# A change to a kernel

A Trainium2 kernel in Tile. Each change is traced through the code before it is run; then its result is given, and at the end why.

## The inputs

From the reference program:

~~~python
D_MODEL = 1024
BATCH = 1
SEQ = 1024
DEPTH = 1
GRID_W = 64
NA_WIDTH = D_MODEL // 2
NA_HEADS = 8
NA_HEAD_DIM = NA_WIDTH // NA_HEADS
WIN_ROWS_MAX = 8
WIN_COLS = 16
POOL_WIDTH = D_MODEL - NA_WIDTH
POOL_WINDOWS = (2, 4, 8, 16)
POOL_GROUPS = len(POOL_WINDOWS)
POOL_GROUP_DIM = POOL_WIDTH // POOL_GROUPS
MIX_WIDTH = NA_WIDTH + POOL_WIDTH
IN_WIDTH = 3 * NA_WIDTH + POOL_WIDTH
D_FF = -(-8 * D_MODEL // (3 * 256)) * 256
EPS = 1e-6
kernel_name = "hybrid_neighbourhood_attn_multiscale_pool_block"
_drawn_inputs = setup_inputs
def setup_inputs(seed: int = 0) -> dict:
    key = jax.random.key(seed)
    ks = jax.random.split(key, 14)
    f32 = jnp.float32
    nrm = lambda k, shape, fan_in: jax.random.normal(k, shape, f32) * fan_in ** -0.5
    gain = lambda k, shape: 1.0 + 0.02 * jax.random.normal(k, shape, f32)
    return {
        "x": jax.random.normal(ks[0], (BATCH, SEQ, D_MODEL), f32),
        "norm1_g": gain(ks[1], (DEPTH, D_MODEL)),
        "w_in": nrm(ks[2], (DEPTH, D_MODEL, IN_WIDTH), D_MODEL),
        "q_norm_g": gain(ks[3], (DEPTH, NA_HEAD_DIM)),
        "k_norm_g": gain(ks[4], (DEPTH, NA_HEAD_DIM)),
        "rpb": 0.1 * jax.random.normal(ks[5], (DEPTH, NA_HEADS, 2 * WIN_ROWS_MAX - 1, 2 * WIN_COLS - 1), f32),
        "w_pool": nrm(ks[6], (DEPTH, POOL_GROUPS, POOL_GROUP_DIM, POOL_GROUP_DIM), POOL_GROUP_DIM),
        "pool_scale": gain(ks[7], (DEPTH, POOL_WIDTH)),
        "w_out": nrm(ks[8], (DEPTH, MIX_WIDTH, D_MODEL), MIX_WIDTH),
        "norm2_g": gain(ks[9], (DEPTH, D_MODEL)),
        "w_gate": nrm(ks[10], (DEPTH, D_MODEL, D_FF), D_MODEL),
        "w_up": nrm(ks[11], (DEPTH, D_MODEL, D_FF), D_MODEL),
        "w_down": nrm(ks[12], (DEPTH, D_FF, D_MODEL), D_FF),
    }
def setup_inputs(seed=0):
    import zlib
    import numpy as np
    out = dict(_drawn_inputs(seed))
    spreads = {}
    factors = {'norm1_g': 4.401,
     'q_norm_g': 8.0,
     'k_norm_g': 8.0,
     'rpb': 17.868,
     'pool_scale': 4.978,
     'norm2_g': 12.57}
    for name, (base, spread) in spreads.items():
        noise = np.random.default_rng([zlib.crc32(name.encode()), seed]).standard_normal(out[name].shape)
        drawn = base * np.exp(spread * noise) if base else spread * noise
        out[name] = __import__('jax').numpy.asarray(drawn.astype(out[name].dtype))
    for name, factor in factors.items():
        out[name] = (out[name] * factor).astype(out[name].dtype)
    return out
~~~

## The kernel

This version passes the check below. Parts that the changes do not touch are left out, as marked.

~~~python
from contextlib import ExitStack
from functools import partial
import concourse.bass as bass
import concourse.tile as tile
from concourse import mybir
from concourse._compat import with_exitstack
from concourse.masks import make_identity
F32 = mybir.dt.float32
F32R = mybir.dt.float32r
AF = mybir.ActivationFunctionType
ALU = mybir.AluOpType
AX = mybir.AxisListType
PSUM = bass.MemoryType.PSUM
P = 128
DM = 1024
T = 1024
KC = DM // P
NT = T // P
NPAIR = 4
HD = 64
DFF = 2816
NFC = DFF // P
EPS = 1e-6
NEG = -1.0e30
BIG = 3.0e38
CG0 = [0, 1, 3, 4]
COLPAT = [0, 1, 1, 2]
RQ = [[0, 1], [0, 1, 2], [1, 2, 3], [2, 3]]
KE = 2
W0 = 42
KSS = 6
WARM = 17
CYC = [3, 3, 3, 4, 4, 4, 4, 4, 4, 4, 4, 5, 5, 5, 4, 4]
R0 = 22
FIRST = [3, 3, 4, 4, 4, 4, 4, 4, 4, 4, 4]
CYC3 = CYC
WCYC = [1] + [2] * 10 + [3]
POOL_W = [2, 4, 8, 16]
DGROUPS = [3, 4, 4]
NPF = NFC // 2
EARLY = 4
RING = 10
SLOTS = 45
LEADP = 3
@with_exitstack
def hybrid_block(ctx, tc, xT, xt, w1, wu, rpbx, wpool, wout, wgu, wd, g2, sm, out):
    nc = tc.nc
    cp = ctx.enter_context(tc.tile_pool(name="cp", bufs=1))
    dp = ctx.enter_context(tc.tile_pool(name="dp", bufs=1, space=bass.MemoryType.DRAM))
    yd = [dp.tile([P, T], F32, name=f"yd_{g}") for g in range(4)]
    sp = ctx.enter_context(tc.tile_pool(name="sp", bufs=SLOTS))
    tq_ = ExitStack()
    tq = tq_.enter_context(tc.tile_pool(name="tq", bufs=3))
    mmp = ctx.enter_context(tc.tile_pool(name="mmp", bufs=3, space=PSUM))
    stp = ctx.enter_context(tc.tile_pool(name="stp", bufs=4, space=PSUM))
    pop = ctx.enter_context(tc.tile_pool(name="pop", bufs=1, space=PSUM))
    def slot(dt, name, shape=None):
        return sp.tile(shape or [P, 1024], dt, tag="t4", name=name)
    def touch(a):
        nc.gpsimd.memset(a.bitcast(F32)[:, 0:1], 0.0)
    def bank(pool, name):
        return pool.tile([P, 512], F32, tag="b", name=name)
    sm_sb = cp.tile([P, 14], F32, name="sm_sb")
    g1_sb, psc_sb, gqk = sm_sb[:, 0:8], sm_sb[:, 8:12], sm_sb[:, 12:14]
    qscale = cp.tile([P, 1], F32, name="qscale")
    ident = cp.tile([P, P], F32, name="ident")
    make_identity(nc, ident)
    vx = cp.tile([P, NT], F32, name="vx")
    evx = cp.tile([P, NT], F32, name="evx")
    rstd = cp.tile([P, NT], F32, name="rstd")
    pin = pin_act = pin_dve = False
    def mm(*a, **k):
        i = nc.tensor.matmul(*a, **k)
        if pin:
            tc.keep_in_program_order(i)
    def tr(*a):
        i = nc.tensor.transpose(*a)
        if pin:
            tc.keep_in_program_order(i)
    def rsqrt(pool, y, v, n, nm):
        a = pool.tile([P, max(n, 16)], F32, name=f"rsq_{nm}", tag=f"rsq{n}")[:, :n]
        keep(nc.scalar.activation(a, v, AF.Ln))
        keep(nc.scalar.activation(y, a, AF.Exp, scale=-0.5))
        keepd(nc.vector.tensor_tensor(out=a, in0=y, in1=y, op=ALU.mult))
        keepd(nc.vector.scalar_tensor_tensor(out=a, in0=a, scalar=-0.5, in1=v, op0=ALU.mult, op1=ALU.mult))
        keepd(nc.vector.scalar_tensor_tensor(out=y, in0=a, scalar=1.5, in1=y, op0=ALU.add, op1=ALU.mult))
    def keep(i):
        if pin_act:
            tc.keep_in_program_order(i)
    def keepd(i):
        if pin_dve:
            tc.keep_in_program_order(i)
    def split(h, l, src):
        keep(nc.scalar.copy(h, src))
        keepd(nc.vector.tensor_tensor(out=l, in0=src, in1=h.bitcast(F32), op=ALU.subtract))
    raws = {}
    def fetch(key, src, shape, mk=None):
        name = "raw_" + "_".join(str(i) for i in key)
        raws[key] = mk(name) if mk else slot(F32, name, shape)
        nc.sync.dma_start(out=raws[key], in_=src)
    def cook(key, h, l):
        split(h, l, raws.pop(key))
    def mm3(ps, lh, ll, rh, rl, start, stop):
        mm(ps, lh, rh, start=start, stop=False)
        mm(ps, lh, rl, start=False, stop=False)
        mm(ps, ll, rh, start=False, stop=stop)
    xh, xl = [], []
    wp_h, wp_l = {}, {}
    def fetch_w1(p, kk):
        fetch(("w1", p, kk), w1[p, :, 2 * kk : 2 * kk + 2, :], [P, 2, 384])
    def fetch_first():
        w = slot(F32, "raw_w1_0_0", [P, 2, 384])
        x = slot(F32, "raw_x_0")
        raws["w1", 0, 0], raws["x", 0] = w, x
        nc.sync.dma_start(out=x[:, :512], in_=xT[0][:, :512])
        nc.sync.dma_start(out=w[:, 0], in_=w1[0, :, 0, :])
        nc.scalar.dma_start(out=sm_sb, in_=sm)
        nc.sync.dma_start(out=x[:, 512:], in_=xT[0][:, 512:])
        nc.sync.dma_start(out=w[:, 1], in_=w1[0, :, 1, :])
    def cook_w1_(p, kk):
# ... lines 121 to 125 left out
        if p == kk == 0:
            raw = raws.pop(("w1", 0, 0))
            yield
            split(hs[:, 0], ls[:, 0], raw[:, 0])
            yield
            split(hs[:, 1], ls[:, 1], raw[:, 1])
        else:
            cook(("w1", p, kk), hs, ls)
    def cook_w1(p, kk):
        for _ in cook_w1_(p, kk):
            pass
    def cook_x_(k):
        raw = raws.pop(("x", k))
        h = slot(F32R, f"xh_{k}")
        l = slot(F32R, f"xl_{k}")
        n = 512 if k == 0 else T
        for c in range(0, T, n):
            cs = slice(c, c + n)
            keep(nc.scalar.activation(h[:, cs], raw[:, cs], AF.Copy, scale=g1_sb[:, k : k + 1]))
            nc.vector.scalar_tensor_tensor(
                out=l[:, cs],
                in0=raw[:, cs],
                scalar=g1_sb[:, k : k + 1],
                in1=h[:, cs].bitcast(F32),
                op0=ALU.mult,
                op1=ALU.subtract,
            )
            yield
        xh.append(h)
        xl.append(l)
    def cook_x(k):
        for _ in cook_x_(k):
            pass
    kT, qT, vn, vs = {}, {}, {}, {}
    def proj_mm(p, t, ps, k):
        mm3(
            ps[:, :384],
            xh[k][:, t * P : t * P + P],
            xl[k][:, t * P : t * P + P],
            wp_h[p, k],
            wp_l[p, k],
            k == 0,
            k == KC - 1,
        )
    def proj_pass(p, t, ps, k, i):
        ts_ = slice(t * P, t * P + P)
        mm(
            ps[:, :384],
            (xl if i == 2 else xh)[k][:, ts_],
            (wp_l if i == 1 else wp_h)[p, k],
            start=k == 0 and i == 0,
            stop=k == KC - 1 and i == 2,
        )
    def proj_alloc(p):
        qh = slot(F32R, f"qh_{p}")
        ql = slot(F32R, f"ql_{p}")
        kh = slot(F32R, f"kh_{p}")
        kl = slot(F32R, f"kl_{p}")
        vnh = slot(F32R, f"vnh_{p}", [P, NT, P])
        vnl = slot(F32R, f"vnl_{p}", [P, NT, P])
        kT[p], qT[p], vn[p] = (kh, kl), (qh, ql), (vnh, vnl)
        for a in (qh, ql, kh, kl, vnh[:, 0], vnl[:, 0]):
            touch(a)
    qks = {}
    y8s = {}
    def proj_stats(p, tt, pss, mid=None):
        v8 = tq.tile([P, 8], F32, name=f"v8_{p}_{tt}", tag="v8")
        y8 = tq.tile([P, 8], F32, name=f"y8_{p}_{tt}", tag="y8")
        y8s[p, tt] = y8
        for i, ps in enumerate(pss):
            t = 2 * tt + i
            sq = tq.tile([P, 256], F32, name=f"sq_{p}_{t}", tag="sq", bufs=2)
            keep(nc.scalar.activation(sq, ps[:, :256], AF.Square))
            s4 = tq.tile([P, 4], F32, name=f"s4_{p}_{t}", tag="s4")
            keepd(
                nc.vector.tensor_reduce(
                    out=s4, in_=sq.rearrange("p (h d) -> p h d", d=HD), axis=AX.X, op=ALU.add
                )
            )
            keepd(
                nc.vector.tensor_scalar(
                    out=v8[:, 4 * i : 4 * i + 4],
                    in0=s4,
                    scalar1=1.0 / HD,
                    scalar2=evx[:, t : t + 1],
                    op0=ALU.mult,
                    op1=ALU.add,
                )
            )
        if mid:
            mid(p, 2 * tt, pss)
        rsqrt(tq, y8, v8, 8, f"q{p}_{tt}")
    def new_qn(p, t):
        return tq.tile([P, 256], F32, name=f"qn_{p}_{t}", tag="qn", bufs=5)
    def take(p, t, ps):
        qn = new_qn(p, t)
        nc.scalar.copy(qn, ps[:, :256])
        proj_vals(p, t, [ps])
        return qn
    def proj_norm(p, tt, pss):
        y8 = y8s.pop((p, tt))
        qk = []
        for i, ps in enumerate(pss):
            qn = new_qn(p, 2 * tt + i) if p == 0 else ps
            keepd(
                nc.vector.tensor_tensor(
                    out=qn.rearrange("p (h d) -> p h d", d=HD),
                    in0=ps[:, :256].rearrange("p (h d) -> p h d", d=HD),
                    in1=y8[:, 4 * i : 4 * i + 4].unsqueeze(2).to_broadcast([P, 4, HD]),
                    op=ALU.mult,
                )
            )
            qk.append(qn)
        qks[p, tt] = qk
    def proj_vals(p, t0, pss):
        vnh, vnl = vn[p]
        for t, ps in enumerate(pss, t0):
            keep(nc.scalar.activation(vnh[:, t, :], ps[:, 256:384], AF.Copy, scale=rstd[:, t : t + 1]))
            keepd(
                nc.vector.scalar_tensor_tensor(
                    out=vnl[:, t, :],
                    in0=ps[:, 256:384],
                    scalar=rstd[:, t : t + 1],
                    in1=vnh[:, t, :].bitcast(F32),
                    op0=ALU.mult,
                    op1=ALU.subtract,
                )
            )
    def proj_evac_a(p, tt, pss):
        proj_stats(p, tt, pss)
        proj_norm(p, tt, pss)
    def proj_evac_b(p, tt, pool=stp):
        (kh, kl), (qh, ql) = kT[p], qT[p]
        qk = qks.pop((p, tt))
        pt = bank(pool, f"qkt_{p}_{tt}")
        for s in range(2):
            for i in range(2):
                tr(
                    pt[:, s * 256 + i * P : s * 256 + i * P + P], qk[i][:, s * P : s * P + P], ident
                )
        c = slice(tt * 256, tt * 256 + 256)
        qo = [a.rearrange("p (h b q i) -> p h q b i", h=2, b=4, q=2)[:, tt // 2, tt % 2] for a in (qh, ql)]
        qi = pt[:, 0:256].rearrange("p (b i) -> p b i", b=4)
        keep(nc.scalar.activation(qo[0], qi, AF.Copy, scale=qscale))
        keepd(
            nc.vector.scalar_tensor_tensor(
                out=qo[1], in0=qi, scalar=qscale, in1=qo[0].bitcast(F32), op0=ALU.mult, op1=ALU.subtract
            )
        )
        split(kh[:, c], kl[:, c], pt[:, 256:512])
    def proj_shift(p):
        vs[p] = tuple(slot(F32R, f"vs{n}_{p}", [P, 2, 4, P]) for n in "hl")
        for nat, sh in zip(vn[p], vs[p]):
            n4 = nat.bitcast(F32).rearrange("p (r c) n -> p r c n", c=2)
            s4 = sh.bitcast(F32)
            nc.sync.dma_start(out=s4[0:96, 0], in_=n4[32:128, :, 0, :])
            nc.sync.dma_start(out=s4[96:128, 0], in_=n4[0:32, :, 1, :])
            nc.sync.dma_start(out=s4[0:32, 1], in_=n4[96:128, :, 0, :])
            nc.sync.dma_start(out=s4[32:128, 1], in_=n4[0:96, :, 1, :])
    mixf = {}
    wps = []
    def u_pool(up, hook):
        ones = up.tile([P, P], F32, name="ones", bufs=1)
        nc.gpsimd.memset(ones, 1.0)
        edge = up.tile([P, 4, 16], F32, name="edge", bufs=1)
        for g, w in enumerate(POOL_W):
            h = w // 2
            for t in range(h):
# ... lines 294 to 297 left out
        for half in range(2):
            ps = bank(stp, f"rb_{half}")
            dg = up.tile([P, 4, P], F32, name=f"dg_{half}", tag="dg", bufs=1)
            for i in range(4):
                t = 4 * half + i
                nc.vector.tensor_scalar(
                    out=dg[:, i], in0=ident, scalar1=rstd[:, t : t + 1], scalar2=None, op0=ALU.mult
                )
            mm(ps, ones, dg.rearrange("p i n -> p (i n)"), start=True, stop=True)
            nc.vector.tensor_copy(rb[:, half * 512 : half * 512 + 512], ps)
        us = {}
        def u_mm(g):
            wh, wl = wus[g]
            u = up.tile([P, T + 32], F32, name=f"u_{g}", tag="u")
            us[g] = u
            nc.gpsimd.memset(u[:, 0:16], 0.0)
            nc.gpsimd.memset(u[:, T + 16 : T + 32], 0.0)
            uv = u[:, 16 : 16 + T].rearrange("p (r k c e) -> p r c k e", r=4, k=4, c=8)
            rv = rb.rearrange("p (r c k e) -> p r c k e", r=4, c=8, k=4)
            for half in range(2):
                ps = bank(mmp, f"pu_{g}_{half}")
                hs = slice(half * 512, half * 512 + 512)
                for k in range(KC):
                    mm3(ps, wh[:, k], wl[:, k], xh[k][:, hs], xl[k][:, hs], k == 0, k == KC - 1)
                pv = ps.rearrange("p (r c k e) -> p r c k e", r=2, c=8, k=4)
                for i in range(2):
                    R = 2 * half + i
                    nc.vector.tensor_tensor(out=uv[:, R], in0=pv[:, i], in1=rv[:, R], op=ALU.mult)
                if g == half == 0:
                    hook()
        def u_win(g):
            u = us[g]
            w = POOL_W[g]
            hw = w // 2
            cur = u
            step = 1
            while step < w:
                nx = up.tile([P, T + 32], F32, name=f"pw_{g}_{step}", tag="pw")
                m = step // 2
                lo, hi = (1, T + 32) if step == 1 else (step, T + 32 - step)
                if step == 1:
                    a, c = cur[:, 0 : T + 31], cur[:, 1 : T + 32]
                else:
                    a, c = cur[:, lo - m : hi - m], cur[:, lo + m : hi + m]
                nc.vector.tensor_tensor(out=nx[:, lo:hi], in0=a, in1=c, op=ALU.add)
                cur = nx
                step *= 2
            o = 16
            nc.vector.tensor_tensor(
                out=cur[:, o : o + hw], in0=cur[:, o : o + hw], in1=edge[:, g, 0:hw], op=ALU.mult
            )
            if hw > 1:
                e0 = o + T - hw + 1
                nc.vector.tensor_tensor(
                    out=cur[:, e0 : e0 + hw - 1],
                    in0=cur[:, e0 : e0 + hw - 1],
                    in1=edge[:, g, 9 : 8 + hw],
                    op=ALU.mult,
                )
            d = slot(F32, f"d_{g}")
            dh = slot(F32R, f"dh_{g}")
            dl = slot(F32R, f"dl_{g}")
            nc.vector.scalar_tensor_tensor(
                out=d, in0=cur[:, o : o + T], scalar=1.0 / w, in1=u[:, o : o + T], op0=ALU.mult, op1=ALU.subtract
            )
            split(dh, dl, d)
            y = slot(F32, f"y_{g}")
            yv = y.rearrange("p (r c k e) -> p r k c e", r=4, c=8, k=4)
            wph, wpl = wps[0][:, g], wps[1][:, g]
            for half in range(2):
                ps = bank((stp, pop)[half], f"py_{g}_{half}")
                hs = slice(half * 512, half * 512 + 512)
                mm3(ps, wph, wpl, dh[:, hs], dl[:, hs], True, True)
                pv = ps.rearrange("p (r k c e) -> p r k c e", r=2, k=4, c=8)
                for i in range(2):
                    nc.scalar.activation(
                        yv[:, 2 * half + i], pv[:, i], AF.Copy, scale=psc_sb[:, g : g + 1]
                    )
            nc.sync.dma_start(out=yd[g], in_=y)
        for g in range(4):
# ... lines 378 to 380 left out
            if g < 3:
                cook_wu(g + 1)
            u_mm(g)
            if g:
                u_win(g - 1)
                cook_w1(1, g - 1)
        cook_w1(1, 3)
        return u_win
    wus = {}
    def fetch_wu(g):
        fetch(("wu", g), wu[g], [P, KC, P])
    def cook_wu(g):
        wus[g] = (slot(F32R, f"wuh_{g}", [P, KC, P]), slot(F32R, f"wul_{g}", [P, KC, P]))
        cook(("wu", g), *wus[g])
    su = ExitStack()
    up = su.enter_context(tc.tile_pool(name="up", bufs=2))
    fetch_first()
    warm = slot(F32R, "warm", [P, 256])
    nc.vector.memset(warm.bitcast(F32), 0.0)
    ps = bank(stp, "warm_ps")
    for _ in range(WARM):
        mm(ps[:, :256], warm[:, :P], warm, start=True, stop=True)
    for i in range(4):
# ... lines 404 to 406 left out
        fetch(("x", 2 * i + 1), xT[2 * i + 1], [P, T])
    for t in range(NT):
        fetch(("xt", t), xt[t], None)
    fetch_wu(0)
    fetch(("wp",), wpool, [P, 4, P])
    pin_act = True
    for i in range(4):
        if i:
            cook_w1(0, i)
            cook_x(2 * i)
        else:
            g = cook_w1_(0, 0)
            next(g)
            for _ in cook_x_(0):
                next(g, None)
        cook_x(2 * i + 1)
    ssx = cp.tile([P, NT], F32, name="ssx")
    for t in range(NT):
        raw = raws.pop(("xt", t))
        keep(nc.scalar.activation(raw, raw, AF.Square, accum_out=ssx[:, t : t + 1]))
    pin_act = False
    fetch_wu(1)
    proj_alloc(0)
    cook_wu(0)
    pj = [bank(pl, f"pj_0_{t}") for t, pl in enumerate((mmp, mmp, mmp, stp, stp, pop, stp, stp))]
    pin = True
    for k in range(KC):
        ts = range(8 if k < KE else 6)
        for h in ((0, 1, 2),) if k > 1 else ((0, 1), (2,)) if k else ((0,), (1,), (2,)):
            for t in ts:
                for i in h:
                    proj_pass(0, t, pj[t], k, i)
        if k == KSS:
            nc.vector.tensor_scalar(
                out=vx, in0=ssx, scalar1=1.0 / DM, scalar2=EPS, op0=ALU.mult, op1=ALU.add
            )
            nc.vector.tensor_scalar(out=evx, in0=vx, scalar1=EPS, scalar2=None, op0=ALU.mult)
            rsqrt(tq, rstd, vx, NT, "x")
            nc.vector.scalar_tensor_tensor(
                out=qscale, in0=gqk[:, 0:1], scalar=-(HD**-0.5), in1=gqk[:, 1:2], op0=ALU.mult, op1=ALU.mult
            )
    pin_act = pin_dve = True
    def pair(tt):
        pss = pj[2 * tt : 2 * tt + 2]
        proj_stats(0, tt, pss, proj_vals)
        proj_norm(0, tt, pss)
    def turn(tt):
        proj_evac_b(0, tt, (mmp, mmp, pop, stp)[tt])
    pair(0)
    pair(1)
    for k in range(KE, KC):
        proj_mm(0, 6, pj[6], k)
    turn(0)
    pair(2)
    for k in range(KE, KC):
        if k == 5:
            turn(1)
        proj_mm(0, 7, pj[7], k)
    turn(2)
    pair(3)
    pin = pin_act = pin_dve = False
    wp_hl = slot(F32R, "wp_hl", [P, 2, 4, P])
    wps += [wp_hl[:, 0], wp_hl[:, 1]]
    cook(("wp",), *wps)
    u_win = u_pool(up, lambda: turn(3))
    def attn_alloc(p):
        mf = slot(F32, f"mixf_{p}")
        mixf[p] = mf
        touch(mf)
        proj_shift(p)
    nbs = {}
    def load_bias(p, b):
        for H in range(2):
            if b == 2:
                nbs[p, 2, H] = nbs[p, 1, H]
                continue
            nb = ap.tile([P, 2, 384], F32, name=f"nb_{p}_{b}_{H}", tag="nb", bufs=4)
            nc.sync.dma_start(out=nb, in_=rpbx[p, COLPAT[b], :, H])
            nc.gpsimd.tensor_scalar(out=nb, in0=nb, scalar1=-1.0, scalar2=1.0, op0=ALU.mult, op1=ALU.mult)
            nbs[p, b, H] = nb
    blocks = [(p, b) for p in range(NPAIR) for b in range(4)]
    es = {}
    HH = [(H, j) for H in range(2) for j in range(2)]
    def scores(p, b):
        kv = [a.rearrange("p (r n) -> p r n", n=256) for a in kT[p]]
        qv = [a.rearrange("p (h b n) -> p h b n", h=2, b=4) for a in qT[p]]
        c0 = CG0[b] * 32
        pss = {(H, j): bank(stp, f"s_{p}_{b}_{H}_{j}") for H, j in HH}
        for H in range(2):
            for n, (x, y) in enumerate(((0, 0), (0, 1), (1, 0))):
                for j in range(2):
                    js = slice(64 * j, 64 * j + 64)
                    mm(
                        pss[H, j][:, :384],
                        qv[x][js, H, b],
                        kv[y][js, H : H + 3, c0 : c0 + P],
# ... lines 503 to 506 left out
        for H in range(2):
            sm = tp.tile([P, 2], F32, name=f"sm_{p}_{b}_{H}", tag="sm")
            r = tp.tile([P, 2], F32, name=f"r_{p}_{b}_{H}", tag="r")
            for j in range(2):
                e[H, j] = tp.tile([P, 384], F32, name=f"e_{p}_{b}_{H}_{j}", tag="e", bufs=8)
                m = tp.tile([P, 1], F32, name=f"m_{p}_{b}_{H}_{j}", tag="m", bufs=4)
                nc.vector.tensor_tensor_reduce(
                    out=e[H, j],
                    in0=pss[H, j][:, :384],
                    in1=nbs[p, b, H][:, j],
                    scale=1.0,
                    scalar=BIG,
                    op0=ALU.add,
                    op1=ALU.min,
                    accum_out=m,
                )
                nc.scalar.activation(
                    e[H, j], e[H, j], AF.Exp, bias=m, scale=-1.0, accum_out=sm[:, j : j + 1]
                )
            nc.vector.reciprocal(r, sm)
            for j in range(2):
                a = e[H, j]
                def norm(out, in0, s1):
                    nc.gpsimd.tensor_scalar(
                        out=out, in0=in0, scalar1=s1, scalar2=1.0, op0=ALU.mult, op1=ALU.mult
                    )
                rj = r[:, j : j + 1]
                if H == 0:
                    norm(a, a, rj)
                else:
                    norm(e[0, j][0:64, 256:384], a[0:64, 0:128], rj[0:64])
                    norm(a[:, 128:384], a[:, 128:384], rj)
    def transposes(p, b):
        e = es.pop((p, b))
        pts = [bank(stp, f"pt_{p}_{b}_{j}") for j in range(3)]
        for j in range(2):
            for i in range(5):
                src = e[0, j][:, i * P : i * P + P] if i < 3 else e[1, j][:, (i - 2) * P : (i - 1) * P]
                tr(pts[2][:, j * P : j * P + P] if i == 4 else pts[j][:, i * P : i * P + P], src, ident)
        for j in range(2):
            split(pthl[0][:, j, 0:512], pthl[1][:, j, 0:512], pts[j])
        split(
            pthl[0][:, :, 512:640], pthl[1][:, :, 512:640], pts[2][:, :256].rearrange("p (j i) -> p j i", j=2)
        )
    def values(p, b):
        po = bank(pop, f"po_{p}_{b}")
        pv = po.rearrange("p (j n) -> p j n", j=2)
        for R in range(4):
            base = [0, 2, 5, 8][R] * 64
            q0, nq = RQ[R][0] * 64, len(RQ[R]) * 64
            dst = pv[:, :, q0 : q0 + nq]
            if b == 0 or b == 3:
                vh, vl = (a[:, 2 * R + (b == 3), :] for a in vn[p])
            else:
                vh, vl = (a[:, b - 1, R, :] for a in vs[p])
            ph, pl = (a[:, :, base : base + nq] for a in pthl)
            mm(dst, vh, ph, start=R == 0, stop=False, skip_group_check=True)
            mm(dst, vh, pl, start=False, stop=False, skip_group_check=True)
            mm(dst, vl, ph, start=False, stop=R == 3, skip_group_check=True)
        mv = mixf[p].rearrange("p (q b i) -> p q b i", q=4, b=4)
        for j in range(2):
            pr = slice(64 * j, 64 * j + 64)
            nc.scalar.copy(mv[pr, :, b, :], pv[pr, j].rearrange("p (q i) -> p q i", q=4))
    def step(v, more):
        if v < len(blocks):
            if v % 4 == 0:
                attn_alloc(v // 4)
            scores(*blocks[v])
            if v + 1 < len(blocks):
                load_bias(*blocks[v + 1])
        if 1 < v <= len(blocks):
            values(*blocks[v - 2])
        more(4 * v)
        more(4 * v + 1)
        if 0 < v <= len(blocks):
            transposes(*blocks[v - 1])
        more(4 * v + 2)
        more(4 * v + 3)
    late = []
    def flush():
        while late:
            proj_evac_b(late.pop(), 3)
    def g_proj(p):
        proj_alloc(p)
        last = p + 1 == NPAIR
        qns = {}
        def finish(t, ps):
            qns[t] = take(p, t, ps)
            if t % 2:
                proj_evac_a(p, t // 2, [qns.pop(t - 1), qns.pop(t)])
                if t > 1:
                    proj_evac_b(p, t // 2 - 1)
        def together(ts, hook):
            pss = [bank(mmp, f"pj_{p}_{t}") for t in ts]
            for kk in range(4):
                for t, ps in zip(ts, pss):
                    for k in (2 * kk, 2 * kk + 1):
                        proj_mm(p, t, ps, k)
                        yield
                hook(kk)
            for t, ps in zip(ts, pss):
                finish(t, ps)
        yield from together((0, 1), lambda kk: flush() if kk == 2 else None)
        for t in range(2, NT - 3 * last):
            ps = bank(mmp, f"pj_{p}_{t}")
            for k in range(KC):
                proj_mm(p, t, ps, k)
                yield
            finish(t, ps)
            if last:
                if t == 2:
                    for g in range(4):
                        mixf[4 + g] = slot(F32, f"yr_{g}")
                        nc.sync.dma_start(out=mixf[4 + g], in_=yd[g])
            else:
                if t == 5:
                    fetch_w1(p + 1, 0)
                if t == 6:
                    cook_w1(p + 1, 0)
        if last:
            yield from together((5, 6, 7), first_wo)
        late.append(p)
        if p + 1 < NPAIR:
            for i in range(1, 4):
                fetch_w1(p + 1, i)
                cook_w1(p + 1, i)
    mix = {}
    def alloc_mix(cs, hfs=(0, 1)):
        if len(cs) == 2:
            for hf in hfs:
                for nm in range(2):
                    s_ = slot(F32R, f"mx_{cs[0]}_{hf}_{nm}", [P, 2, 512])
                    for i, c in enumerate(cs):
                        mix[c, hf, nm] = s_[:, i]
        else:
            for nm in range(2):
                s_ = slot(F32R, f"mx_{cs[0]}_{nm}")
                for hf in range(2):
                    mix[cs[0], hf, nm] = s_[:, 512 * hf : 512 * hf + 512]
    def split_mix(c, hf, eh=nc.scalar, el=nc.gpsimd):
        src = mixf[c][:, 512 * hf : 512 * hf + 512]
        h, l = mix[c, hf, 0], mix[c, hf, 1]
        if eh is nc.scalar:
            eh.copy(h, src)
        else:
            eh.tensor_copy(h, src)
        el.tensor_tensor(out=l, in0=src, in1=h.bitcast(F32), op=ALU.subtract)
    def first_mix(cs):
        alloc_mix(cs, (0,))
        split_mix(cs[0], 0, nc.gpsimd, nc.vector)
        split_mix(cs[1], 0, nc.scalar, nc.vector)
    def first_wo(kk):
        if kk == 0:
            fetch_wo(2, 0)
# ... lines 661 to 672 left out
    def fetch_wo(c2, nh):
        fetch(("wo", c2, nh), wout[c2, nh], [P, 2, 512])
    def cook_wo(c2, nh):
        ts_ = [slot(F32R, f"wo_{c2}_{nh}_{nm}", [P, 2, 512]) for nm in range(2)]
        raw = raws.pop(("wo", c2, nh))
        for i in range(2):
            split(ts_[0][:, i], ts_[1][:, i], raw[:, i])
        for i in range(2):
            for nm in range(2):
                wo[2 * c2 + i, nh, nm] = ts_[nm][:, i]
    def w_out(t, nh, cs, n):
        ps = bank(stp if n else mmp, f"pw_{t}_{nh}_{n}")
        ns = slice(nh * 512, nh * 512 + 512)
        ts_ = slice(t % 4 * P, t % 4 * P + P)
        hf = t // 4
        for i, c in enumerate(cs):
            mm3(
                ps,
# ... lines 691 to 696 left out
            )
            yield
        nc.vector.tensor_tensor(out=x2[t][:, ns], in0=ps, in1=x2[t][:, ns], op=ALU.add)
    six = (4, 5, 6, 7, 0, 1)
    eight = six + (2, 3)
    x2 = []
    def g_dense():
        for p in range(1, 4):
            yield from g_proj(p)
        for cs in ((4, 5), (6, 7), (0, 1)):
            alloc_mix(cs, (1,))
        x2.extend(slot(F32, f"x2_{t}") for t in range(4))
        for t in range(4):
            nc.sync.dma_start(out=x2[t], in_=xt[t])
        yield "wo"
        for c2 in (2, 3):
            fetch_wo(c2, 1)
        gs = [w_out(t, 0, six, 0) for t in range(3)]
        for i in range(len(six)):
            for g in gs:
                next(g)
                yield
        for g in gs:
            next(g, None)
        yield from w_out(3, 0, six, 0)
        cook_wo(2, 1)
        fetch_wo(0, 1)
# ... lines 724 to 728 left out
        for t in range(4):
            for i, _ in enumerate(w_out(t, 1, six, 0)):
                if i % 3 == 2 and t < 3:
                    split_mix(six[2 * t + i // 3], 1, nc.scalar, (nc.gpsimd, nc.vector)[i // 3])
                yield
            x2.append(slot(F32, f"x2_{4 + t}"))
            nc.sync.dma_start(out=x2[4 + t], in_=xt[4 + t])
            if t == 1:
# ... lines 737 to 742 left out
        for t in (4, 5):
            gs[t - 4] = w_out(t, 0, eight, 0)
            for _ in six:
                next(gs[t - 4])
                yield
        tail.extend(gs[:2])
    tail = []
    def run(n):
        for _ in range(n):
            if next(dense, "end") in ("wo", "end"):
                return True
        return False
    dense = g_dense()
    pin = True
    run(R0)
    u_win(3)
    su.close()
    sa = ExitStack()
    ap = sa.enter_context(tc.tile_pool(name="ap", bufs=1))
    tp = sa.enter_context(tc.tile_pool(name="tp", bufs=3))
    pthl = [ap.tile([P, 2, 640], F32R, name=f"pt_{h}") for h in "hl"]
    load_bias(0, 0)
    def more(u):
        if u < 11:
            run(FIRST[u])
        elif u < 43:
            run((CYC if u < 27 else CYC3)[(u - 11) % 16])
        elif u == 43:
            run(1000)
        elif u > W0:
            run(WCYC[min(u - W0 - 1, len(WCYC) - 1)])
    for v in range(len(blocks) + 1):
        if v % 4 == 3:
            flush()
        step(v, more)
    run(1000)
    values(*blocks[-1])
    pin = False
    sa.close()
    alloc_mix((3,))
    for hf in range(2):
        split_mix(3, hf)
    for t in range(4):
        for nh in range(2):
            for _ in w_out(t, nh, (2, 3), 1):
                pass
    for g in tail:
        for _ in g:
            pass
    tq_.close()
    sm2 = ctx.enter_context(tc.tile_pool(name="sm2", bufs=3))
    rg = ctx.enter_context(tc.tile_pool(name="rg", bufs=RING))
    x2d = [dp.tile([P, DM], F32, name=f"x2d_{t}") for t in range(NT)]
    gsd = [dp.tile([7, P, 512], F32, name=f"gsd_{f}") for f in range(NPF)]
    g2b = slot(F32, "g2b")
    nc.sync.dma_start(out=g2b, in_=g2.to_broadcast([P, DM]))
    junk = slot(F32, "junk")
    banks2 = (mmp, mmp, pop)
    nbk = 0
    ACTO = {}
    h2 = {}
    def act_op(o):
        ACTO[o] = [
            [slot(F32R, f"b{o}_{q}_{nm}", [P, 2, 512]) for nm in "hl"] for q in range(2)
        ]
    def turn_op(o, tt, srcs):
        nonlocal nbk
        ts_ = slice(tt % 2 * 256, tt % 2 * 256 + 256)
        for q in range(2):
            pt = bank(banks2[nbk % 3], f"ht_{o}_{tt}_{q}")
            nbk += 1
            for s in range(2):
                for i in range(2):
                    k = 2 * q + s
                    tr(
                        pt[:, s * 256 + i * P : s * 256 + i * P + P], srcs[i][:, k * P : k * P + P], ident
                    )
            hi, lo = ACTO[o][q]
            split(hi[:, :, ts_], lo[:, :, ts_], pt.rearrange("p (s n) -> p s n", s=2))
    def norm2(tt):
        v = sm2.tile([P, 16], F32, name=f"v2_{tt}", tag="v2")[:, :2]
        y = sm2.tile([P, 16], F32, name=f"y2_{tt}", tag="y2")[:, :2]
        for i in range(2):
            t = 2 * tt + i
            ss = sm2.tile([P, 16], F32, name=f"s2_{t}", tag="s2")[:, :1]
            nc.scalar.dma_start(out=x2d[t], in_=x2[t])
            nc.scalar.activation(junk, x2[t], AF.Square, accum_out=ss)
            nc.vector.tensor_scalar(
                out=v[:, i : i + 1], in0=ss, scalar1=1.0 / DM, scalar2=EPS, op0=ALU.mult, op1=ALU.add
            )
        rsqrt(sm2, y, v, 2, f"h{tt}")
        for i in range(2):
            t = 2 * tt + i
            h2[t] = x2[t]
            nc.vector.scalar_tensor_tensor(
                out=h2[t], in0=x2[t], scalar=y[:, i : i + 1], in1=g2b, op0=ALU.mult, op1=ALU.mult
            )
        if tt < 2:
# ... lines 841 to 845 left out
        for i in range(2):
            t = 2 * tt + i
            a, b_ = h2.pop(t - 4), h2.pop(t)
            a0, a1, b0, b1 = a[:, :512], a[:, 512:], b_[:, :512], b_[:, 512:]
            nc.vector.tensor_tensor(out=a0, in0=b0, in1=a0, op=ALU.subtract)
            nc.vector.tensor_tensor(out=t2[:, i], in0=b1, in1=a0, op=ALU.subtract)
            nc.gpsimd.tensor_tensor(out=b0, in0=b1, in1=b0, op=ALU.subtract)
            nc.gpsimd.tensor_tensor(out=a1, in0=a1, in1=t2[:, i], op=ALU.subtract)
            lows.append((a0, a1))
            highs.append((b0, b1))
        src = {
            "t2": [t2[:, 0], t2[:, 1]],
            "t3": [h[0] for h in highs],
# ... lines 859 to 861 left out
        }
        for o in src:
            turn_op(o, tt - 2, src[o])
    MF = [(m, f) for f in range(NPF) for m in range(2)]
    raww, sums, wop = {}, {}, {}
    def fetch_w(i):
        m, f = MF[i]
        raww[i] = []
        for j in range(2):
            r = slot(F32, f"raw_{'gu'[m]}_{f}_{j}", [P, 2, 512])
            nc.sync.dma_start(out=r, in_=wgu[m, f, j])
            raww[i].append(r)
        (r0, r1) = raww[i]
        sums[i] = {"11": r0[:, 0], "12": r1[:, 0], "22": r1[:, 1], "s3": r0[:, 1], "s4": r1[:, 0]}
    def sum_w(i):
        m, f = MF[i]
        r0, r1 = raww[i]
        sa = slot(F32, f"sa_{m}_{f}", [P, 2, 512])
        s1, s2 = sa[:, 0], sa[:, 1]
        tt = nc.gpsimd.tensor_tensor
        tt(out=s1, in0=r0[:, 1], in1=r1[:, 1], op=ALU.add)
        tt(out=s2, in0=s1, in1=r0[:, 0], op=ALU.subtract)
        tt(out=r0[:, 1], in0=r0[:, 0], in1=r0[:, 1], op=ALU.subtract)
        sums[i]["s1"], sums[i]["s2"] = s1, s2
    def cook_w(i, o):
        w = slot(F32R, f"w_{i}_{o}", [P, 2, 512])
        wop[i, o] = w
        if o == "s4":
            x = sums[i]["12"]
            nc.gpsimd.tensor_tensor(out=x, in0=x, in1=sums[i]["s2"], op=ALU.subtract)
        split(w[:, 0], w[:, 1], sums[i][o])
    def product(i, ps, wo_, bo, chain, parts=range(4)):
        w = wop.pop((i, wo_))
        for k in range(4):
            h, l = ACTO[bo][k // 2]
            sl = slice(k * P, k * P + P)
            ops = ((w[:, 0, sl], h[:, k % 2]), (w[:, 0, sl], l[:, k % 2]), (w[:, 1, sl], h[:, k % 2]))
            for n, (x, y) in enumerate(ops):
                mm(
                    ps,
# ... lines 902 to 908 left out
    def new_res(i):
        m, f = MF[i]
        res[i] = [
            rg.tile([P, 2, 512], F32, tag="w", name=f"{'gu'[m]}r_{f}_{c}") for c in range(2)
        ]
    def add(out, ps, b_):
        nc.vector.tensor_tensor(out=out, in0=ps, in1=b_, op=ALU.add)
    def settle(i, c, l, src):
        if i % 2 == 0:
            nc.scalar.activation(res[i][c][:, l], src, AF.Silu)
        else:
            g = res[i - 1][c][:, l]
            eng = nc.vector if c == l == 0 else nc.gpsimd
            eng.tensor_tensor(out=res[i][c][:, l], in0=src, in1=g, op=ALU.mult)
    def first(i, ps):
        new_res(i)
        product(i, ps, "11", "11", False)
        nc.scalar.copy(res[i][0][:, 1], ps)
    def second(i, ps):
        product(i, ps, "12", "21", True)
        settle(i, 0, 0, ps)
    def rest(i, y, z, w, after, mid=None):
        a, b_ = res[i]
        u2, u3 = a[:, 1], b_[:, 1]
        ps = bank(y, f"y_{i}")
# ... lines 934 to 960 left out
        tt = nc.gpsimd.tensor_tensor
        tt(out=sa[:, 0], in0=a[:, 1], in1=b_[:, 1], op=ALU.add)
        tt(out=sa[:, 1], in0=sa[:, 0], in1=a[:, 0], op=ALU.subtract)
        tt(out=sb[:, 0], in0=a[:, 0], in1=a[:, 1], op=ALU.subtract)
        tt(out=sb[:, 1], in0=b_[:, 0], in1=sa[:, 1], op=ALU.subtract)
# ... lines 966 to 1002 left out
    LATE = ("s2", "s3", "s1", "22", "s4")
# ... lines 1004 to 1010 left out
        for _ in range(3):
# ... lines 1012 to 1014 left out
        def after(o):
            cook_w(nxt, o)
            if nxt == EARLY and o == "s2":
                cook_w(nxt, "11")
            if nxt == EARLY and o == "s1":
                cook_w(nxt, "12")
# ... lines 1021 to 1028 left out
        def after(o):
            if i + 1 < len(MF):
                cook_w(i + 1, o)
        x, *yzw = sets[i % 2]
        ps = bank(x, f"x_{i}")
# ... lines 1034 to 1040 left out
    def quad(c, i, l):
        return x2[c + 4 * i][:, 512 * l : 512 * l + 512]
    ORDER = ((0, "11"), (1, "21"), (4, "t2"), (5, "t3"), (2, "t4"), (3, "t1"), (6, "22"))
    SUMS = {"t2": (("t1", "12", "11"), ("t2", "22", "t1")), "t3": (("t3", "22", "12"), ("t4", "21", "t2"))}
# ... lines 1045 to 1050 left out
    def quads(g, *qs):
        for q in qs:
            r, cc = int(q[0]) - 1, int(q[1]) - 1
            wq[g][q] = []
            for p0, n in halves[g]:
                w = slot(F32, f"raw_d_{q}_{p0}", [P, 2, 512])[:, :n]
                nc.sync.dma_start(out=w, in_=wd[r, cc, :, p0 : p0 + n])
                wq[g][q].append(w)
        if "12" in qs:
            wq[g]["t2"] = [slot(F32, f"dt2_{p0}", [P, 2, 512])[:, :n] for p0, n in halves[g]]
            wq[g]["t1"], wq[g]["t3"], wq[g]["t4"] = (wq[g][q] for q in ("11", "12", "21"))
    rawa = {}
    def load_a(g, o):
        rawa[g, o] = []
        for p0, n in halves[g]:
            r = slot(F32, f"raw_a{o}_{p0}", [P, 2, 512])[:, :n]
            for y in range(n):
                nc.sync.dma_start(out=r[:, y], in_=gsd[p0 + y][o])
            rawa[g, o].append(r)
    def split_a(g, o, x):
        p0, n = halves[g][x]
        a = [slot(F32R, f"a{o}_{p0}_{nm}", [P, 2, 512])[:, :n] for nm in "hl"]
        split(*a, rawa[g, o][x])
        opnd[g, o, x] = a
    def split_b(g, o, bo, x):
        p0, n = halves[g][x]
        b_ = []
        for nm in "hl":
            if nm == "h" or g == 0:
                t = rg.tile([P, 2, 512], F32R, tag="w", name=f"db{bo}_{p0}_{nm}")
            else:
                t = slot(F32R, f"db{bo}_{p0}_{nm}", [P, 2, 512])
            b_.append(t[:, :n])
        split(*b_, wq[g][bo][x])
        opnd[g, bo, x] = b_
    def block_sum(g, o, a, b_, x):
        w = wq[g]
        keepd(nc.vector.tensor_tensor(out=w[o][x], in0=w[a][x], in1=w[b_][x], op=ALU.subtract))
# ... lines 1089 to 1110 left out
    def upto(n):
        nonlocal done
        while done < min(n, len(stream)):
            for f in stream[done][0]:
                f()
            stream[done][1]()
            done += 1
    def down(g, ps, c, o, bo, chain, n0=0, n1=512):
# ... lines 1119 to 1132 left out
    def ship(c, i, l, n0=0, n1=512):
        t = c + 4 * i
        ns = slice(512 * l + n0, 512 * l + n1)
        nc.sync.dma_start(out=out[t][:, ns], in_=x2[t][:, ns])
    def dadd(out, ps, b_):
        keepd(nc.vector.tensor_tensor(out=out, in0=ps, in1=b_, op=ALU.add))
    A, B = sets
    PLAN = ((A, False), (A, True), (B, False), (A, False), (A, True), (B, False), (B, True))
    DEST = (None, (0, 0), None, (1, 1), (1, 0), (1, 1), (0, 1))
# ... lines 1142 to 1152 left out
        last = g == len(DGROUPS) - 1
# ... lines 1154 to 1182 left out
def _tau(a):
    return a.reshape(4, 4, 8, 8, -1).transpose(0, 2, 1, 3, 4).reshape(T, -1)
# ... lines 1185 to 1188 left out
    half, cg, rq, c8 = p // 64, p // 32 % 2, p // 8 % 4, p % 8
# ... lines 1190 to 1206 left out
):
# ... lines 1208 to 1217 left out
    small += [np.tile(np.asarray(g)[0], 2)[None] for g in (q_norm_g, k_norm_g)]
# ... lines 1219 to 1232 left out
    args = [
        nc.dram_tensor(f"in_{n}", a.shape, mybir.dt.from_np(a.dtype), kind="ExternalInput").ap()
        for n, a in arrays.items()
    ]
    out = nc.dram_tensor("out_x", (NT, P, DM), F32, kind="ExternalOutput").ap()
# ... lines 1238 to 1246 left out
~~~

## The check

Each version is built for the chip and then run in the instruction-level simulator with its race detector on. The run must end, and the outputs must be finite and agree with the reference within bounds. A version can fail by a data race, a semaphore race, a deadlock, NaN or inf, wrong values, a read of memory that it has not written, or a refusal by the build. The simulator fills memory that was never written with NaN and refuses most reads of bytes that still belong to an earlier tile. Tile gives a tile its slot at its first write; tiles of one tag take their slots in the order in which the code first writes them, while other ready work may be reordered; a deadlock over slots is found when the kernel is built.

## Change 1, to the kernel above

~~~diff
--- before.py
+++ after.py
@@ -28,13 +28,12 @@
 RQ = [[0, 1], [0, 1, 2], [1, 2, 3], [2, 3]]
 KE = 2
 W0 = 42
-KSS = 6
 WARM = 17
 CYC = [3, 3, 3, 4, 4, 4, 4, 4, 4, 4, 4, 5, 5, 5, 4, 4]
 R0 = 22
 FIRST = [3, 3, 4, 4, 4, 4, 4, 4, 4, 4, 4]
 CYC3 = CYC
-WCYC = [1] + [2] * 10 + [3]
+WCYC = [1, 4, 4, 1, 1] + [2] * 6 + [3]
 POOL_W = [2, 4, 8, 16]
 DGROUPS = [3, 4, 4]
 NPF = NFC // 2
@@ -188,20 +187,24 @@
             touch(a)
     qks = {}
     y8s = {}
-    def proj_stats(p, tt, pss, mid=None):
-        v8 = tq.tile([P, 8], F32, name=f"v8_{p}_{tt}", tag="v8")
-        y8 = tq.tile([P, 8], F32, name=f"y8_{p}_{tt}", tag="y8")
-        y8s[p, tt] = y8
-        for i, ps in enumerate(pss):
+    v8s = {}
+    def stats_a(p, tt, srcs):
+        v8s[p, tt] = []
+        for i, src in enumerate(srcs):
             t = 2 * tt + i
             sq = tq.tile([P, 256], F32, name=f"sq_{p}_{t}", tag="sq", bufs=2)
-            keep(nc.scalar.activation(sq, ps[:, :256], AF.Square))
+            keep(nc.scalar.activation(sq, src[:, :256], AF.Square))
             s4 = tq.tile([P, 4], F32, name=f"s4_{p}_{t}", tag="s4")
             keepd(
                 nc.vector.tensor_reduce(
                     out=s4, in_=sq.rearrange("p (h d) -> p h d", d=HD), axis=AX.X, op=ALU.add
                 )
             )
+            v8s[p, tt].append(s4)
+    def stats_b(p, tt):
+        v8 = tq.tile([P, 8], F32, name=f"v8_{p}_{tt}", tag="v8")
+        for i, s4 in enumerate(v8s[p, tt]):
+            t = 2 * tt + i
             keepd(
                 nc.vector.tensor_scalar(
                     out=v8[:, 4 * i : 4 * i + 4],
@@ -212,9 +215,11 @@
                     op1=ALU.add,
                 )
             )
-        if mid:
-            mid(p, 2 * tt, pss)
-        rsqrt(tq, y8, v8, 8, f"q{p}_{tt}")
+        v8s[p, tt] = v8
+    def stats_c(p, tt):
+        y8 = tq.tile([P, 8], F32, name=f"y8_{p}_{tt}", tag="y8")
+        y8s[p, tt] = y8
+        rsqrt(tq, y8, v8s.pop((p, tt)), 8, f"q{p}_{tt}")
     def new_qn(p, t):
         return tq.tile([P, 256], F32, name=f"qn_{p}_{t}", tag="qn", bufs=5)
     def take(p, t, ps):
@@ -252,9 +257,11 @@
                 )
             )
     def proj_evac_a(p, tt, pss):
-        proj_stats(p, tt, pss)
+        stats_a(p, tt, pss)
+        stats_b(p, tt)
+        stats_c(p, tt)
         proj_norm(p, tt, pss)
-    def proj_evac_b(p, tt, pool=stp):
+    def proj_evac_b(p, tt, pool=mmp):
         (kh, kl), (qh, ql) = kT[p], qT[p]
         qk = qks.pop((p, tt))
         pt = bank(pool, f"qkt_{p}_{tt}")
@@ -323,8 +330,8 @@
                 for i in range(2):
                     R = 2 * half + i
                     nc.vector.tensor_tensor(out=uv[:, R], in0=pv[:, i], in1=rv[:, R], op=ALU.mult)
-                if g == half == 0:
-                    hook()
+                if 2 * g + half < 3:
+                    hook(2 * g + half + 1)
         def u_win(g):
             u = us[g]
             w = POOL_W[g]
@@ -423,11 +430,16 @@
     ssx = cp.tile([P, NT], F32, name="ssx")
     for t in range(NT):
         raw = raws.pop(("xt", t))
-        keep(nc.scalar.activation(raw, raw, AF.Square, accum_out=ssx[:, t : t + 1]))
+        acc = ssx[:, t : t + 1]
+        if t % 2:
+            nc.vector.tensor_tensor_reduce(
+                out=raw, in0=raw, in1=raw, scale=1.0, scalar=0.0, op0=ALU.mult, op1=ALU.add, accum_out=acc
+            )
+        else:
+            keep(nc.scalar.activation(raw, raw, AF.Square, accum_out=acc))
     pin_act = False
     fetch_wu(1)
     proj_alloc(0)
-    cook_wu(0)
     pj = [bank(pl, f"pj_0_{t}") for t, pl in enumerate((mmp, mmp, mmp, stp, stp, pop, stp, stp))]
     pin = True
     for k in range(KC):
@@ -436,39 +448,43 @@
             for t in ts:
                 for i in h:
                     proj_pass(0, t, pj[t], k, i)
-        if k == KSS:
-            nc.vector.tensor_scalar(
-                out=vx, in0=ssx, scalar1=1.0 / DM, scalar2=EPS, op0=ALU.mult, op1=ALU.add
-            )
-            nc.vector.tensor_scalar(out=evx, in0=vx, scalar1=EPS, scalar2=None, op0=ALU.mult)
-            rsqrt(tq, rstd, vx, NT, "x")
-            nc.vector.scalar_tensor_tensor(
-                out=qscale, in0=gqk[:, 0:1], scalar=-(HD**-0.5), in1=gqk[:, 1:2], op0=ALU.mult, op1=ALU.mult
-            )
+    for t in (6, 7):
+        for k in range(KE, KC):
+            proj_mm(0, t, pj[t], k)
     pin_act = pin_dve = True
+    stats_a(0, 0, pj[:2])
+    keepd(nc.vector.tensor_scalar(out=vx, in0=ssx, scalar1=1.0 / DM, scalar2=EPS, op0=ALU.mult, op1=ALU.add))
+    keepd(nc.vector.tensor_scalar(out=evx, in0=vx, scalar1=EPS, scalar2=None, op0=ALU.mult))
+    stats_b(0, 0)
+    rsqrt(tq, rstd, vx, NT, "x")
+    stats_c(0, 0)
+    proj_norm(0, 0, pj[:2])
+    cook_wu(0)
+    keepd(
+        nc.vector.scalar_tensor_tensor(
+            out=qscale, in0=gqk[:, 0:1], scalar=-(HD**-0.5), in1=gqk[:, 1:2], op0=ALU.mult, op1=ALU.mult
+        )
+    )
+    proj_vals(0, 0, pj[:2])
     def pair(tt):
         pss = pj[2 * tt : 2 * tt + 2]
-        proj_stats(0, tt, pss, proj_vals)
+        stats_a(0, tt, pss)
+        stats_b(0, tt)
+        proj_vals(0, 2 * tt, pss)
+        stats_c(0, tt)
         proj_norm(0, tt, pss)
-    def turn(tt):
-        proj_evac_b(0, tt, (mmp, mmp, pop, stp)[tt])
-    pair(0)
+    proj_evac_b(0, 0)
     pair(1)
-    for k in range(KE, KC):
-        proj_mm(0, 6, pj[6], k)
-    turn(0)
     pair(2)
-    for k in range(KE, KC):
-        if k == 5:
-            turn(1)
-        proj_mm(0, 7, pj[7], k)
-    turn(2)
-    pair(3)
     pin = pin_act = pin_dve = False
     wp_hl = slot(F32R, "wp_hl", [P, 2, 4, P])
     wps += [wp_hl[:, 0], wp_hl[:, 1]]
     cook(("wp",), *wps)
-    u_win = u_pool(up, lambda: turn(3))
+    def hook(tt):
+        proj_evac_b(0, tt)
+        if tt == 1:
+            pair(3)
+    u_win = u_pool(up, hook)
     def attn_alloc(p):
         mf = slot(F32, f"mixf_{p}")
         mixf[p] = mf
@@ -578,6 +594,8 @@
             values(*blocks[v - 2])
         more(4 * v)
         more(4 * v + 1)
+        if v % 4 == 3:
+            flush()
         if 0 < v <= len(blocks):
             transposes(*blocks[v - 1])
         more(4 * v + 2)
@@ -607,7 +625,7 @@
             for t, ps in zip(ts, pss):
                 finish(t, ps)
         yield from together((0, 1), lambda kk: flush() if kk == 2 else None)
-        for t in range(2, NT - 3 * last):
+        for t in range(2, NT - 2 * last):
             ps = bank(mmp, f"pj_{p}_{t}")
             for k in range(KC):
                 proj_mm(p, t, ps, k)
@@ -624,7 +642,7 @@
                 if t == 6:
                     cook_w1(p + 1, 0)
         if last:
-            yield from together((5, 6, 7), first_wo)
+            yield from together((6, 7), first_wo)
         late.append(p)
         if p + 1 < NPAIR:
             for i in range(1, 4):
@@ -772,8 +790,6 @@
         elif u > W0:
             run(WCYC[min(u - W0 - 1, len(WCYC) - 1)])
     for v in range(len(blocks) + 1):
-        if v % 4 == 3:
-            flush()
         step(v, more)
     run(1000)
     values(*blocks[-1])
~~~

### Trace

1. The diff, hunk by hunk.
- Constants: `KSS` goes; `WCYC` becomes `[1, 4, 4, 1, 1] + [2] * 6 + [3]`.
- `proj_stats` splits into `stats_a`, `stats_b` and `stats_c` (tags `sq`, `s4`, `v8`, `y8`, dictionary `v8s`).
- `proj_evac_a` calls the three parts; the default pool of `proj_evac_b` goes from `stp` to `mmp`, both PSUM, tag `b`.
- `u_mm` calls `hook(2 * g + half + 1)` three times.
- The square sums alternate between ScalarE and VectorE (`ssx`); `cook_wu(0)` moves down.
- Pair 0's tail is rewritten: tiles 6 and 7 finish first, then statistics, `rstd`, `qscale`, values, one turn, pairs 1 and 2; `hook(1)` runs pair 3.
- `step` calls `flush()` between `more(4 * v + 1)` and `transposes`.
- In `g_proj` the last pair has single tiles 2 to 5, then `together((6, 7), first_wo)`.
- The main loop loses its `flush()` before `step`.

2. Removed names. `KSS` was read only in the removed `if k == KSS`, among printed lines. `proj_stats` was called by `proj_evac_a` and `pair`, both rewritten. `turn` is replaced by `hook`. Nothing printed still names them.

3. Statistics. `stats_a` appends two `s4` tiles out of three slots, `stats_b` reads both and stores `v8`, and `stats_c` pops it. For pair 0, `evx` is written between `stats_a` and `stats_b`, and `stats_b` is its first reader. `rstd` is written before `proj_vals(0, 0, ...)`, and `qscale` before `proj_evac_b(0, 0)`. Each read follows its writer in code, so Tile's dependencies order them.

4. Is the new `tensor_tensor_reduce` sound? It reads `raw` twice, writes it back and accumulates from 0.0 with add into `ssx[:, t : t + 1]`. All operands are fp32 in SBUF and both inputs are the same tile, so they start in one quadrant, which avoids the VectorE two-quadrant hang that the Trainium skill's VectorE page describes. The attention code uses the same arguments, with `BIG` as the seed of a min; zero is the seed of a sum. Closed by those operands.

5. PSUM slots during pair 0. The eight `pj` banks are mmp 0, 1, 2; stp 3, 4, 6, 7; pop 5. `qkt_0_0` is the fourth mmp tile. All readers of `pj_0_0` (`stats_a`, `proj_norm`, `proj_vals`) stand before it, and its transposes come after every pair-0 projection matmul, so it can take that bank. `rb_0` and `rb_1` take the banks of pj 3 and pj 4, which pairs 1 and 2 release. `pu_0_0` takes `pj_0_1`'s bank, and `qkt_0_1` can take a bank that `qkt_0_0` or `pj_0_2` has released. Tiles 6 and 7 keep their stp banks until `pair(3)` in `hook(1)`, ahead of the first `py` tile, which is in `u_win(0)` after `u_mm(1)`. No cycle appears.

6. `qn` has five slots. Tiles 0 to 4 fill them. `qn_0_5` needs tile 0, which is read by the turn before `pair(2)`. `qn_0_6` and `qn_0_7` come after the turn of pair 1. `hook(2)` and `hook(3)` read `qks` entries already set. The slot order holds.

7. `cook_wu(0)` makes its two `t4` tiles after `proj_alloc(0)`, as earlier, and no other `t4` tile is printed between the old and new places. Its only new constraint is being pinned behind pair 0's statistics. Those depend on projection matmuls that do not read `wus`.

8. Where does `flush()` fall at v = 3 and v = 7, now that its bank is in mmp? Yields per pair: 8 tiles times 8 is 64, 192 in all. `R0` gives 22, `FIRST` gives 3 + 3 + 9 * 4 = 42, total 64 after u = 10. One `CYC` round is 9 + 32 + 15 + 8 = 64. At v = 3, u = 11, 12, 13 run 3 + 3 + 3 = 9 yields of pair 2, inside `together((0, 1), ...)`. Two banks, `pj_2_0` and `pj_2_1`, are open, and `qkt_1_3` is the third of three. v = 7 repeats this one `CYC` round later. Both fit, provided the previous turn's bank drains, which needs only its own evacuation.

9. Where does it fall at v = 11? After u = 42 the count is 64 + 128 = 192, so all yields of the three pairs are spent. At u = 43, `run(1000)` finishes `g_proj(3)`, executes `late.append(p)` with p = 3, and stops on `yield "wo"`. In `step(11)`, `more(44)` runs `WCYC[1]` = 4 and `more(45)` runs `WCYC[2]` = 4. These enter `gs = [w_out(t, 0, six, 0) for t in range(3)]`, each with `bank(stp if n else mmp, ...)` and n = 0, therefore mmp.

10. Eight calls of `next(g)` visit t = 0, 1, 2, 0, 1, 2, 0, 1. So `pw_0_0_0` has three of its six `mm3` groups, `pw_1_0_0` three, and `pw_2_0_0` two. All three mmp banks are written, and none has reached its closing `nc.vector.tensor_tensor(out=x2[t][:, ns], in0=ps, ...)`, which is the only reader and comes after all six groups.

11. Then `flush()` pops p = 3 and calls `proj_evac_b(3, 3)`, whose `pt = bank(pool, ...)` is a fourth live mmp tile. Can its first write wait harmlessly? `pin` is True from before `run(R0)` until after `values(*blocks[-1])`, so `tr` and `mm` are both kept in program order on TensorE. The transposes into `qkt_3_3` precede the remaining `pw` matmuls. The slot frees only after a `pw` accumulation finishes, and that lies behind those transposes. This is a closed cycle. Earlier mmp tiles cannot help, since the three slots belong to the `pw` tiles.

12. Was the cycle absent before? The old `flush()` ran ahead of `step(11)` and took its bank from stp, so no mmp slot was asked for. The omitted lines of `g_dense` stand after the `gs` loop and `w_out(3, 0, six, 0)`, which at this moment is only eight of eighteen yields in, so they do not bear on it.

13. The last pair's `together((6, 7), first_wo)` opens two mmp banks. Part of `first_wo` is left out, but its printed neighbours are SBUF fetches and splits. The yield count stays 64.

14. Weighing: statistics, hooks and the square sums close on their order in code. The pinned request for a fourth mmp bank while three unfinished accumulations hold all three is certain on every schedule. It concerns slots, so the forecast is a deadlock found when the kernel is built, before any numerical result exists.

Verdict before the run: it deadlocks (chance of passing: 4 in 100).

### Result

The version deadlocked.

~~~text
DeadlockException: Deadlock detected!
Tile nb_3_3_0_3537 (needed by I-3538, InstDMACopy from kernel.py::500) is waiting for a slot of tag 'nb' of pool 'ap' (bufs=4); all of that tag's slots are held by nb_3_0_0_3147, nb_3_0_1_3150, nb_3_1_0_3289, nb_3_1_1_3292.
Tile qkt_3_3_3199 (needed by I-3200, InstMatmult from kernel.py::76) is waiting for a slot of tag 'b' of pool 'mmp' (bufs=3); all of that tag's slots are held by pw_0_0_0_3172, pw_1_0_0_3176, pw_2_0_0_3180.
Tile mx_4_1_1_3090 (needed by I-3489, InstTensorTensor from kernel.py::671) is waiting for a slot of tag 't4' of pool 'sp' (bufs=45); all of that tag's slots are held by kh_3_2339, kl_3_2340, mixf_0_1136, mixf_1_1798, mixf_2_2524, mixf_3_3233, mx_0_0_0_3028, mx_0_0_1_3029, mx_4_0_0_2959, mx_4_0_1_2960, mx_4_1_0_3089, mx_6_0_0_2983, mx_6_0_1_2984, qh_3_2337, ql_3_2338, raw_wo_1_0_3474, raw_wo_1_1_3476, vnh_2_1615, vnh_3_2341, vnl_2_1616, vnl_3_2342, vsh_2_2526, vsh_3_3235, vsl_2_2527, vsl_3_3236, wo_0_0_0_3046, wo_0_0_1_3047, wo_0_1_0_3468, wo_0_1_1_3469, wo_2_0_0_2977, wo_2_0_1_2978, wo_2_1_0_ [cut]
If the tiles on a line above must be live at the same time, raise bufs= for their tag or give some of them another tag.
  line 1257, in kernel: with tile.TileContext(nc, schedule_with_timeline_sim=True) as tc:
~~~

## Trying a fix

Step 11 found this: qkt_3_3_3199 waits for tag 'b' of pool 'mmp', bufs=3, held by pw_0_0_0_3172, pw_1_0_0_3176 and pw_2_0_0_3180. A repair can give that one turn a bank outside mmp; stp drains independently of the pw sums. The cut 't4' line and 'nb' are followers.

~~~diff
--- before.py
+++ after.py
@@ -604,5 +604,6 @@
     def flush():
         while late:
-            proj_evac_b(late.pop(), 3)
+            p = late.pop()
+            proj_evac_b(p, 3, stp if p + 1 == NPAIR else mmp)
     def g_proj(p):
         proj_alloc(p)
~~~

At v = 11 the turn now waits for a bank of scores(2, 3), whose softmax reads need finished scores, loaded bias and e slots freed by earlier transposes. Pairs 1 and 2 keep mmp, where only two banks are open. The remaining risk is the t4 space: the new WCYC is two yields ahead of the old one, but values(2, 3) still precedes the half-1 mixes, so vn_2 and vs_2 should be released in time. Chance of passing: 86 in 100.

The patched version passed the check.

The pass confirms that moving the bank for pair 3's last turn to `stp` clears the deadlock. The patch cures the fault: the turn no longer waits for the open sums. Pairs 1 and 2 flush in `mmp` as the change wanted; given up is only that choice for pair 3, whose turn now shares `stp` with scores and transposes. The try's forecast for the t4 space rested partly on left-out lines of `first_wo` and `g_dense`; the pass shows only that the slots suffice in this build. No run tested the other hunks alone, and the patched version was not run on a chip.

## Why change 1 failed

The deciding rule comes from the code, `bufs=3` and `tc.keep_in_program_order`: a pinned TensorE instruction must not wait for a bank whose release needs a later pinned matmul; here the add that reads each `pw` bank waits for such matmuls. Before the change, `flush()` ran ahead of `step` and `proj_evac_b` defaulted to `pool=stp`, so the turn neither met the open sums nor asked for their pool.

On a chip. The build stops while the instructions are being ordered, so no program exists and nothing reaches a chip.

The trace in hindsight. The forecast was right, and steps 9 to 11 decided it.

The patched version's pass settles the doubts of steps 4 to 7 for the check, since its diff leaves those lines alone. It bears out step 8 as well, because pairs 1 and 2 still flush in `mmp`. Step 13 rested partly on the left-out part of `first_wo`; the pass raises no objection to it.

To carry over. When a change moves a helper's PSUM tile to another pool or moves its call, count the unfinished accumulations that hold that pool's slots at each call, including under a changed interleaving table, and see whether pinned order puts their remaining matmuls behind the helper.
